# A change to a kernel

A Trainium2 kernel in raw Bass. Each change is traced through the code before it is run; then its result is given, and at the end why.

## The inputs

From the reference program:

~~~python
D_MODEL = 2048
BATCH = 1
SEQ = 512
DEPTH = 2
MIX_WIDTH = D_MODEL
EPS = 1e-6
BLOCK = 128
NEG = -1e30
SWA_WIDTH = MIX_WIDTH // 2
SWA_HEAD_DIM = 64
SWA_Q_HEADS = SWA_WIDTH // SWA_HEAD_DIM
SWA_KV_HEADS = 2
SWA_GROUP = SWA_Q_HEADS // SWA_KV_HEADS
WINDOW = 128
MLA_WIDTH = MIX_WIDTH - SWA_WIDTH
MLA_V_DIM = 128
MLA_HEADS = MLA_WIDTH // MLA_V_DIM
MLA_NOPE_DIM = 128
MLA_ROPE_DIM = 64
MLA_QK_DIM = MLA_NOPE_DIM + MLA_ROPE_DIM
Q_LORA_RANK = 384
KV_LORA_RANK = 256
ROPE_THETA = 10000.0
A_Q = SWA_Q_HEADS * SWA_HEAD_DIM
A_KV = SWA_KV_HEADS * SWA_HEAD_DIM
A_GATE = SWA_WIDTH
B_GATE = MLA_WIDTH
IN_WIDTH = A_Q + 2 * A_KV + A_GATE + Q_LORA_RANK + KV_LORA_RANK + MLA_ROPE_DIM + B_GATE
DEPTH_2 = 1
N_META = 16
SB_HEADS = 8
SB_HEAD_DIM = D_MODEL // 16
SB_WIDTH = SB_HEADS * SB_HEAD_DIM
POOL_WINDOWS = (2, 4, 8, 16)
POOL_GROUPS = len(POOL_WINDOWS)
POOL_WIDTH = D_MODEL // 2
POOL_GROUP_DIM = POOL_WIDTH // POOL_GROUPS
Q_BLOCK = 128
RMS_EPS = 1e-6
def setup_inputs(seed=0):
    out = dict(first_inputs(seed))
    for name, value in second_inputs(seed + 1).items():
        if name != "x":
            out[name + "_2"] = value
    return out
def setup_inputs(seed=0):
    import zlib
    import numpy as np
    out = dict(_drawn_inputs(seed))
    spreads = {}
    factors = {'attn_norm_g': 6.916,
     'swa_sinks': 3.745,
     'q_a_norm_g': 8.0,
     'kv_a_norm_g': 8.0,
     'meta_tokens_2': 4.388,
     'norm_gain_2': 5.622,
     'final_gain_2': 2.845}
    for name, (base, spread) in spreads.items():
        noise = np.random.default_rng([zlib.crc32(name.encode()), seed]).standard_normal(out[name].shape)
        drawn = base * np.exp(spread * noise) if base else spread * noise
        out[name] = __import__('jax').numpy.asarray(drawn.astype(out[name].dtype))
    for name, factor in factors.items():
        out[name] = (out[name] * factor).astype(out[name].dtype)
    return out
~~~

## The kernel

This version passes the check below. Parts that the changes do not touch are left out, as marked.

~~~python
from contextlib import ExitStack
import concourse.bass as bass
from concourse import mybir
import numpy as np
P = 128
D = 2048
T = 512
KT = D // P
NB = T // P
META = 16
TM = T + META
SWA_GROUPS = 4
MLA_HEADS = 8
ROPE = 64
SB_HEADS = 8
POOL_WINDOWS = (2, 4, 8, 16)
EPS = 1e-6
RAW = 2
RING = 3
MASKED = -1e30
SWA_SCALE = 64.0 ** -0.5
MLA_SCALE = 192.0 ** -0.5
SB_SCALE = 128.0 ** -0.5
C_KA, C_GA, C_CQ, C_CKV, C_KR, C_GB = 1024, 1280, 2304, 2688, 2944, 3008
C2_U, C2_GP, C2_MA, C2_MP = 4096, 5120, 6144, 8192
ALU = mybir.AluOpType
ACT = mybir.ActivationFunctionType
F32 = mybir.dt.float32
F32R = mybir.dt.float32r
AX_X = mybir.AxisListType.X
SCORE_AT = {"swa": (0, 128, 384, 640), "mla": (0, 128, 384, 768), "sb": (0, 144, 416, 816)}
PT_AT = {"swa": (0, 256, 512, 768), "mla": (0, 512, 896, 1152), "sb": (0, 512, 896, 1152)}
PT_COLS = {"swa": 896, "mla": 1280, "sb": 1280}
SB_COLS = 1344
EARLY_READS = {"mla0": range(5), "mla1": range(2), "swa": (0, 1), "sb": (0, 1, 2)}
def plan_groups():
    groups = []
    def group(kind, l, i, ktiles, outs, **more):
        groups.append({**dict(kind=kind, l=l, i=i, chunks=[ktiles[a:a + 2] for a in range(0, len(ktiles), 2)],
                              outs=outs, banks=(0, 1, 2, 3)), **more})
    full = list(range(KT))
    for l in range(2):
        group("cq", l, 0, full, ["cq0", "cq1", "cq2", "kr"])
        group("ckv", l, 0, full, ["ckv0", "ckv1", "k", "v"])
        for i in range(SWA_GROUPS):
            group("swa", l, i, full, ["q0", "q1", "g0", "g1"])
        for i in range(2):
            group("gb", l, i, full, ["g0", "g1", "g2", "g3"])
        for h in range(0, MLA_HEADS, 2):
            group("mla0", l, h // 2, [], ["qn", "qr both", "kn", "v both, half the tokens", "v, other half"],
                  banks=(0, 1, 2, 3, 0))
            group("mla1", l, h // 2, [], ["qn", "kn"], banks=(2, 3))
        for i in range(4):
            group("wo", l, i, full, ["x0", "x1", "x2", "x3"])
    for h in range(SB_HEADS):
        group("sb", 2, h, full, ["q", "k", "v", "g"])
    for i in range(4):
        group("pool", 2, i, full, ["u0", "u1", "g0", "g1"])
    for i in range(8):
        group("mix", 2, i, full, ["a0", "a1", "p0", "p1"])
        group("up", 2, i, list(range(8)), ["a0", "a1", "p0", "p1"])
    for i in range(4):
        group("wo", 2, i, full, ["x0", "x1", "x2", "x3"])
    return groups
def plan_steps():
    groups = plan_groups()
# ... lines 67 to 69 left out
    def chunk(g, what, kts):
        chunks.append((g, what, kts))
        return len(chunks) - 1
    def later(gap, *step):
        rank = {"values": 1, "hi": 2, "output": 2, "read": 3, "mla_norm": 4, "gate_log": 5, "x_rest": 6}.get(step[0], 0)
        waiting.append((slot[0] + gap, rank, number[0], step))
        number[0] += 1
    def product(n, a, m, first, last):
        kind = groups[n]["kind"]
        steps.append(("mm", n, a, m, first, last))
        if last and m in EARLY_READS.get(kind, ()):
            if kind in ("mla0", "mla1"):
                if m < 3:
                    steps.append(("hi", n, m))
                else:
                    later(5 - m, "hi", n, m)
            lag = {1: 1, 3: 3, 4: 2}.get(m) if kind == "mla0" else None
            if lag is None:
                steps.append(("read", n, m))
            else:
                later(lag, "read", n, m)
        slot[0] += 1
        for item in sorted(w for w in waiting if w[0] <= slot[0]):
            steps.append(item[3])
            waiting.remove(item)
    def head(kind, l, h, e, gaps):
        j = len(heads)
        heads.append(dict(kind=kind, l=l, h=h, e=e, j=j))
        for gap, name in gaps:
            later(gap, name, j)
# ... lines 100 to 107 left out
    for n, g in enumerate(groups):
        kind, l, i = g["kind"], g["l"], g["i"]
        if kind == "cq" or (kind == "sb" and i == 0):
            later(26 if n == 0 else 12, "sum_x", l)
        if kind in ("mla0", "mla1"):
# ... lines 113 to 122 left out
        else:
            last = len(g["chunks"]) - 1
            for c, kts in enumerate(g["chunks"]):
                a = chunk(n, kind, kts)
                for m in range(4):
                    product(n, a, m, c == 0, c == last)
                if kind in ("sb", "pool"):
                    steps.append(("meta", n, a, c))
                if kind == "gb" and i == 1 and c == 2:
                    steps.append(("fetch_latents", l, a))
                if kind == "mix" and i == 7 and c < 7:
                    steps.append(("fetch_merged", a, c))
# ... lines 135 to 140 left out
        if kind not in ("mla0", "mla1"):
# ... lines 142 to 150 left out
        if kind == "ckv":
            later(8, "norm_latent", l, 1)
            later(22, "swa_values", l)
        if kind == "swa":
            for k in range(4):
                at = 1 + 7 * k
                head("swa", l, 2 * i + k // 2, k % 2, [(at, "swa_scores"), (at + 5, "transpose"), (at + 7, "values")])
        if kind == "mla0":
            head("mla", l, 2 * i, 0, [(1, "mla_scores"), (1, "mla_norm"), (4, "transpose"), (7, "values"),
                                      (10, "output")])
# ... lines 161 to 163 left out
        if kind in ("sb", "pool"):
# ... lines 165 to 169 left out
        if kind == "pool":
            later(4, "pool", n)
        if kind in ("swa", "gb", "sb", "pool", "mix"):
            at = (4, 7, 10) if kind == "swa" else (2, 4, 6)
            for k in range(4 if kind == "gb" and i == 1 else 1):
                if kind == "gb" and i == 1:
                    at = ((4, 7, 9), (11, 13, 15), (22, 28, 30), (32, 38, 40))[k]
# ... lines 177 to 181 left out
    for at, step in enumerate(steps):
# ... lines 183 to 191 left out
def hybrid_program(nc, a, out):
    groups = plan_groups()
# ... lines 194 to 196 left out
    for gi, g in enumerate(groups):
# ... lines 198 to 204 left out
    for step in steps:
        if step[0] in ("mm", "meta"):
# ... lines 207 to 214 left out
    for c, (gi, what, kts) in enumerate(chunks):
        if what != "pool_w":
            group_done[gi] = chunk_done[c]
    def tile(kind, l, i, m):
        return tile_no[group_at[kind, l, i], m]
# ... lines 220 to 225 left out
    first_sb = next(h["j"] for h in heads if h["kind"] == "sb")
    y_count = {(h["kind"], h["l"], h["h"]): h["y0"] + 1 for h in heads}
    x_scr = [nc.dram_tensor(f"x_scr{l}", (D, T), F32, kind="Internal").ap() for l in range(2)]
    latent_scr = nc.dram_tensor("latent_scr", (2, P, 6 * 2 * T), F32, kind="Internal").ap()
    merged_scr = nc.dram_tensor("merged_scr", (KT, P, 2 * T), F32, kind="Internal").ap()
    with ExitStack() as ctx:
        def sb(name, shape, dt=F32):
            return ctx.enter_context(nc.sbuf_tensor(name, shape, dt))
        def sem(name):
            return ctx.enter_context(nc.semaphore(name))
        act_in = sb("act_in", [P, KT, 2, T], F32R)
        mixed_at = nc.sbuf_base
        mixed = sb("mixed", [P, KT, 2, T], F32R)
# ... lines 239 to 244 left out
        probs = sb("probs", [P, SB_COLS])
        probs2 = sb("probs2", [P, SB_COLS])
        buf = sb("buf", [P, 4, T])
        tmp, gate = buf[:, 0:2, :], buf[:, 2:4, :]
# ... lines 249 to 269 left out
        bank = [ctx.enter_context(nc.psum_tensor(f"bank{i}", [P, T], F32)) for i in range(4)]
        work = [ctx.enter_context(nc.psum_tensor(f"work{i}", [P, T], F32)) for i in range(3)]
        o_bank = ctx.enter_context(nc.psum_tensor("o_bank", [P, T], F32))
        G_ATTN = (0, 16)
        G_NORM2, G_FINAL1, G_FINAL2, G_BOTH = 32, 48, 64, 80
        G_LATENT = ((96, 99), (101, 104))
        G_POOL = 106
        a_flat = act_in[:, :, :, :].rearrange("p k s t -> p (k s t)")
        def latent(i):
            return act_in[:, i, :, :]
        kr_mla = act_in[:, 5, :, :]
        def qn_mla(h):
            return act_in[:, 6 + h % 2, :, :]
        def kn_mla(h):
            return act_in[:, 8 + h % 2, :, :]
        def qr_mla(pair):
            return act_in[:, 10 + pair % 2, :, :]
        def v_mla(pair):
            at = (12 + 2 * (pair % 2)) * 2 * T
            return a_flat[:, at:at + 4 * T].rearrange("p (s b c) -> p s b c", s=2, b=NB)
        def mla_dst(g, m):
            if g["kind"] == "mla1":
                return (qn_mla, kn_mla)[m](1)
            if m < 3:
                return (qn_mla(0), qr_mla(g["i"]), kn_mla(0))[m]
            return v_mla(g["i"])[:, :, 2 * (m - 3):2 * (m - 3) + 2, :].rearrange("p s b c -> p s (b c)")
        y_flat = mixed[:, 8:16, :, :].rearrange("p k s t -> p (k s t)")
        k_swa = y_flat[:, 6144:7168].rearrange("p (s t) -> p s t", s=2)
        v_swa = y_flat[:, 0:1536].rearrange("p (s b c) -> p s b c", s=2, b=NB)
        k_sb = y_flat[:, 0:2 * TM].rearrange("p (s t) -> p s t", s=2)
        q_sb = y_flat[:, 1056:2080].rearrange("p (s t) -> p s t", s=2)
# ... lines 301 to 305 left out
        def x_slot(m):
            return (probs, probs2)[m % 4 // 2][:, T * (m % 2):T * (m % 2) + T]
        def root_buf(n):
            return gate[:, 1, 0:META] if n == META else probs2[:, T:T + n]
        causal, strict = gate[:, 0, 0:P], gate[:, 0, P:2 * P]
        meta = gate[:, 0, 2 * P:2 * P + KT * META].rearrange("p (k t) -> p k t", k=KT)
        def gate_views(gi, part):
            kind = groups[gi]["kind"]
            if kind == "sb":
                return [(gate[:, 0:1, :], tmp[:, 0:1, :])]
            if kind == "gb" and groups[gi]["i"] == 1:
                return [(buf[:, part:part + 1, :], (acc, acc2, sq, r_x)[part][:, :].unsqueeze(1))]
            if kind in ("mix", "gb"):
                return [(buf[:, 2 * k:2 * k + 2, :], mix_gate(k)) for k in range(2)]
            return [(gate[:, :, :], tmp[:, :, :])]
        def mix_gate(k):
            return (probs, probs2)[k][:, 0:2 * T].rearrange("p (k t) -> p k t", k=2)
# ... lines 323 to 327 left out
        tile_ready = sem("tile_ready")
# ... lines 329 to 345 left out
        v_seq = sem("v_seq")
        s_seq = sem("s_seq")
# ... lines 348 to 358 left out
        gate_in = sem("gate_in")
# ... lines 360 to 374 left out
        def score_bank(kind, i):
            if kind == "sb":
                return (work[1][:, 0:128], work[1][:, 128:384], work[2][:, 0:384], work[1][:, :])[i]
            return (work[0][:, 0:128], work[0][:, 128:384], work[1][:, 0:384], work[2][:, :])[i]
        def turn_bank(kind, b):
            return work[((1, 2, 1) if kind == "sb" else (1, 2, 0))[b]]
        def turn_banks(kind, name):
            return {"swa": (0, 1), "mla": (0, 1, 2), "sb": (0, 1) if name == "transpose" else (2,)}[kind]
        LATENTS = 6 * 2 * T
        const_loads = [(a["ident"], ident[:, :]), (a["ones"], ones[:, :]),
                       (a["delta"], delta[:, :]), (a["cos"], cos[:, :]), (a["sin"], sin[:, :]),
                       (a["causal"], causal), (a["strict"], strict),
# ... lines 387 to 389 left out
        N_CONST = len(const_loads)
        def sq_count(k):
            return k + max(0, min(k - 2 * KT, KT))
        def x_source(l, m):
            src = a["xT"] if l == 0 else x_scr[l - 1]
            return src[m * P:(m + 1) * P, :]
        def pieces(c):
# ... lines 397 to 399 left out
            nk, k0 = len(kts), kts[0]
            def rows(w, c0, width):
                return w[k0 * P:(k0 + nk) * P, c0:c0 + width].rearrange("(k p) c -> p k c", p=P)
            if what == "q_b":
# ... lines 404 to 446 left out
        def width(c):
            what = chunks[c][1]
            if groups[chunks[c][0]]["kind"] == "mla1":
                return 128
            return {"q_b": 256, "kv_b": 384, "pool_w": 256}.get(what, 512)
        def n_k(c):
            return 2 if chunks[c][1] == "pool_w" else len(chunks[c][2])
# ... lines 454 to 458 left out
        def _(sp):
            x_reads = [0]
            def load_x(l, m):
                k = x_reads[0]
                if k >= 4:
                    sp.wait_ge(x_read, k - 3)
                if l > 0:
                    sp.wait_ge(x_saved[m % 4], 16 * (KT // 4 * (l - 1) + m // 4 + 1))
                sp.dma_start(x_slot(m), x_source(l, m)).then_inc(x_landed[m % 4], 16)
                x_reads[0] += 1
            sp.dma_start(gains[:, :], a["gains"]).then_inc(gains_in, 16)
            def load_chunk(c):
                if c >= RAW:
                    sp.wait_ge(lo_ready, c - RAW + 1)
                nk = n_k(c)
                for at, src in pieces(c):
                    dst = w_raw[:, c % RAW, 0:nk, at[0]:at[1]]
                    if len(at) == 3:
                        dst = w_raw[at[2]:at[2] + 64, c % RAW, 0:nk, at[0]:at[1]]
                    sp.dma_start(dst, src).then_inc(raw_landed[c % RAW], 16)
            for step in steps:
# ... lines 480 to 486 left out
                elif step[0] == "x_fetch":
# ... lines 488 to 491 left out
                    elif i == 0:
                        sp.wait_ge(tile_ready, tile("up", 2, 7, 3) + 1)
                    for mm in range(4):
                        load_x(l, 4 * i + mm)
                elif step[0] == "fetch_latents":
                    l, c = step[1:]
                    sp.wait_ge(mm_done, chunk_done[c])
                    sp.wait_ge(lat_saved, 16 * (l + 1))
                    sp.dma_start(a_flat[:, 0:LATENTS].bitcast(F32), latent_scr[l]).then_inc(lat_fetched, 16)
                elif step[0] == "fetch_merged":
                    c, k = step[1:]
# ... lines 503 to 513 left out
        def _(act):
            seq, asks, asked_gates = [0], [0], [0]
            def link(ins):
                ins.then_inc(s_seq, 1)
                seq[0] += 1
                act.wait_ge(s_seq, seq[0])
            def asked():
                asks[0] += 1
                act.wait_ge(to_act, asks[0])
            def root_of(n, src):
                asked()
                act.activation(root_buf(n), src[:, 0:n], ACT.Sqrt).then_inc(from_act, 1)
                nc.scalar.preload_act_table_set("natural_log_exp_and_others")
            def gates(gi, part, second):
                views = gate_views(gi, part)
                asked_gates[0] += 1
                act.wait_ge(gate_in, asked_gates[0])
                if not second:
                    for func, scale, bias in ((ACT.Abs, 1.0, 0.0), (ACT.Exp, -1.0, 0.0),
# ... lines 533 to 544 left out
            def split_hi(c):
                act.wait_ge(raw_landed[c % RAW], landed_count[c])
                if c >= RING:
                    act.wait_ge(mm_done, chunk_done[c - RING])
                nk, w = n_k(c), width(c)
                src, dst = w_raw[:, c % RAW, 0:nk, 0:w], w_hi[:, c % RING, 0:nk, 0:w]
                if chunks[c][1] == "swa":
                    src = src.rearrange("p k (x a j c) -> p (k x) a j c", x=2, a=2, j=2)
                    dst = dst.rearrange("p k (x j a c) -> p (k x) a j c", x=2, a=2, j=2)
                    act.activation(dst[:, :, 0], src[:, :, 0], ACT.Copy)
                    src, dst = src[:, :, 1], dst[:, :, 1]
                act.activation(dst, src, ACT.Copy).then_inc(hi_ready, 1)
# ... lines 557 to 581 left out
            for step in steps:
# ... lines 583 to 602 left out
                elif name == "norm_latent":
# ... lines 604 to 607 left out
                    act.wait_ge(latents_ready, l + 1)
                    act.dma_start(latent_scr[l], y_flat[:, 0:LATENTS].bitcast(F32)).then_inc(lat_saved, 16)
                elif name == "evac":
                    g = groups[step[1]]
                    kind, l, i = g["kind"], g["l"], g["i"]
                    if kind == "up" and i < 7:
                        act.wait_ge(tile_ready, tile_no[step[1], 3] + 1)
                        act.dma_start(merged_scr[2 * i:2 * i + 2].rearrange("k p t -> p k t"),
                                      merged[:, :, :, :].rearrange("p k s t -> p k (s t)").bitcast(F32)
# ... lines 617 to 660 left out
                elif name == "sb_exp":
                    asked()
                    act.activation(probs[:, :], probs[:, :], ACT.Exp).then_inc(probs_ready, 1)
                elif name in ("transpose", "transpose2"):
                    h = heads[step[1]]
# ... lines 666 to 676 left out
        def _(pool):
            for c in range(len(chunks)):
# ... lines 679 to 683 left out
                if chunks[c][1] == "swa":
# ... lines 685 to 688 left out
                    raw, hi, lo = raw[:, :, 1], hi[:, :, 1], lo[:, :, 1]
                nc.gpsimd.tensor_tensor(lo, raw, hi, ALU.subtract).then_inc(lo_ready, 1)
        @block.tensor
        def _(pe):
            sums, metas, folds = [0], [0], [0]
            def three(dst, lhs, rhs, start, stop, skip=False):
                pe.matmul(dst, lhs[0], rhs[0], start=start, stop=False, skip_group_check=skip)
                pe.matmul(dst, lhs[0], rhs[1], start=False, stop=False, skip_group_check=skip)
                return pe.matmul(dst, lhs[1], rhs[0], start=False, stop=stop, skip_group_check=skip)
            def partition_sum(src, n):
                pe.wait_ge(sum_in, sums[0] + 1)
                if sums[0] > 0:
                    pe.wait_ge(sum_read, sums[0])
                pe.matmul(work[1][:, 0:n], ones[:, :], src, start=True, stop=True).then_inc(sum_out, 1)
                sums[0] += 1
            def wait_operands(gi, m, kt):
# ... lines 705 to 710 left out
                if (kind == "cq" and l > 0) or (kind == "sb" and i == 0):
                    pe.wait_ge(tile_ready, tile("wo", l - 1, kt // 4, kt % 4) + 1)
                if kind == "mla0" and kt == 0 and i == 0:
                    pe.wait_ge(lat_fetched, 16 * (l + 1))
                if kind == "wo" and l < 2 and i == 0:
                    pe.wait_ge(y_done, y_count["swa", l, kt] if kt < 8 else y_count["mla", l, kt - 8])
                if kind == "up" and i == 0 and kt == 0:
                    pe.wait_ge(y_done, ys)
                    pe.wait_ge(pool_done, 4)
                if kind == "wo" and l == 2 and i == 0:
                    if kt < 14:
                        pe.wait_ge(merged_back[kt // 2], 16)
                    else:
                        pe.wait_ge(tile_ready, tile("up", 2, 7, 3) + 1)
            def product(gi, c, m, first, last):
                g = groups[gi]
                kind, l, i = g["kind"], g["l"], g["i"]
                what, kts = chunks[c][1:]
                if first and bank_before[gi, m] is not None:
                    pe.wait_ge(bank_free, bank_before[gi, m] + 1)
                pe.wait_ge(lo_ready, c + 1)
                hi, lo = w_hi[:, c % RING], w_lo[:, c % RING]
                for kk, kt in enumerate(kts):
                    wait_operands(gi, m, kt)
                    start, stop = first and kk == 0, last and kk == len(kts) - 1
                    if kind == "mla0" and m >= 3:
                        x = latent(3 + kt)
                        for b in range(2):
                            tokens = slice((2 * (m - 3) + b) * P, (2 * (m - 3) + b + 1) * P)
                            ins = three(bank[g["banks"][m]][:, 256 * b:256 * b + 256], (x[:, 0, tokens], x[:, 1, tokens]),
                                        (hi[:, kk, 128:384], lo[:, kk, 128:384]),
                                        start and b == 0, stop and b == 1, skip=True)
                        continue
                    if kind in ("mla0", "mla1"):
                        cols = (128, 256) if kind == "mla0" and m == 1 else (0, 128)
                        x = latent(kt if what == "q_b" else 3 + kt)
                    else:
                        cols = (128 * m, 128 * m + 128)
                        if kind == "up":
                            x = mixed[:, kt + 8 * (m // 2)]
                        elif kind == "wo" and l < 2:
                            x = mixed[:, kt]
                        else:
                            x = act_in[:, kt]
                    ins = three(bank[g["banks"][m]][:, :],
                                (hi[:, kk, cols[0]:cols[1]], lo[:, kk, cols[0]:cols[1]]),
                                (x[:, 0, :], x[:, 1, :]), start, stop)
                ins.then_inc(mm_done, 1)
# ... lines 759 to 773 left out
            def y_before(g):
                return heads[first_sb + g["i"]]["y0"] if g["kind"] == "sb" else ys
            def scores_free(h):
                if h["turn0"]:
                    pe.wait_ge(pt_lo, h["turn0"])
                pe.wait_ge(sum_read, sums[0])
            for step in steps:
# ... lines 781 to 812 left out
                elif name == "swa_values":
                    pe.wait_ge(sum_read, sums[0])
                    pe.wait_ge(tile_ready, tile("ckv", step[1], 0, 3) + 1)
                    for b in range(NB):
                        ins = pe.transpose(work[1][:, b * P:(b + 1) * P], gate[:, 0, b * P:(b + 1) * P], ident[:, :])
                    ins.then_inc(v_turned, 1)
                elif name == "swa_scores":
                    h = heads[step[1]]
                    t, e = h["h"], h["e"]
                    scores_free(h)
                    pe.wait_ge(v_ready, h["l"] + 1)
                    pe.wait_ge(tile_ready, tile("swa", h["l"], t // 2, t % 2) + 1)
                    rows = slice(64 * e, 64 * e + 64)
                    for i in range(NB):
                        k0 = max(0, (i - 1) * P)
                        w = (i + 1) * P - k0
                        dst = (work[0][:, 0:128], work[0][:, 128:384], work[1][:, 0:256], work[1][:, 256:512])[i]
                        q = mixed[rows, t, :, i * P:(i + 1) * P]
                        k = k_swa[rows, :, k0:k0 + w]
                        ins = three(dst, (q[:, 0], q[:, 1]), (k[:, 0], k[:, 1]), True, True)
                        if i % 2:
                            ins.then_inc(scored, 1)
                elif name in ("mla_scores", "sb_scores", "sb_scores2"):
# ... lines 836 to 838 left out
                    if sbk:
                        pe.wait_ge(tile_ready, tile("sb", 2, h["h"], 1) + 1)
                    elif h["h"] % 2:
                        pe.wait_ge(tile_ready, tile("mla1", h["l"], h["h"] // 2, 1) + 1)
                    else:
                        pe.wait_ge(tile_ready, tile("mla0", h["l"], h["h"] // 2, 2) + 1)
                    if sbk:
                        pe.wait_ge(v_ready, 2 + h["h"] + 1)
# ... lines 847 to 849 left out
                    for i in {"mla_scores": range(NB), "sb_scores": range(3), "sb_scores2": (3,)}[name]:
# ... lines 851 to 859 left out
                            ins = pe.matmul(dst, q[:, 1], k[:, 0], start=False, stop=True)
                        else:
                            qn, kn = qn_mla(h["h"]), kn_mla(h["h"])
                            e = ROPE * (h["h"] % 2)
                            qr, kr = qr_mla(h["h"] // 2)[e:e + ROPE], kr_mla[e:e + ROPE]
                            three(dst, (qn[:, 0, blk], qn[:, 1, blk]), (kn[:, 0, 0:w], kn[:, 1, 0:w]), True, False)
                            pe.matmul(dst[:, w - P:w], ident_r[:, :], mask, start=False, stop=False)
                            ins = three(dst, (qr[:, 0, blk], qr[:, 1, blk]), (kr[:, 0, 0:w], kr[:, 1, 0:w]),
                                        False, True)
                        if sbk and i == 1:
                            for b in range(NB):
                                qb = slice(b * P, (b + 1) * P)
# ... lines 872 to 876 left out
                elif name == "sb_values":
                    h = heads[step[1]]
                    scores_free(h)
                    pe.wait_ge(tile_ready, tile("sb", 2, h["h"], 2) + 1)
                    for b in range(NB):
                        ins = pe.transpose(work[1][:, b * P:(b + 1) * P], gate[:, 1, b * P:(b + 1) * P], ident[:, :])
# ... lines 883 to 909 left out
                elif name == "values":
                    h = heads[step[1]]
                    kind, l = h["kind"], h["l"]
                    pe.wait_ge(pt_lo, h["turn0"] + {"swa": 2, "mla": 3, "sb": 4}[kind])
                    if h["y0"] and h["e"] == 0:
                        pe.wait_ge(y_done, h["y0"])
                    if kind == "swa":
                        pe.wait_ge(v_ready, l + 1)
                    if kind == "mla":
                        pe.wait_ge(tile_ready, tile("mla0", l, h["h"] // 2, 4) + 1)
                    if kind == "sb":
                        pe.wait_ge(v_ready, 2 + h["h"] + 1)
# ... lines 922 to 950 left out
                elif name == "finish":
# ... lines 952 to 962 left out
                    pe.wait_ge(roots_ready, 1)
                    pe.matmul(work[2][:, :], ones[:, :], r_x[:, :], start=True, stop=True).then_inc(roots_spread, 1)
        @block.vector
        def _(v):
            seq, got, sums, metas, vts, gates, his = [0], [0], [0], [0], [0], [0], [0]
            def link(ins):
                ins.then_inc(v_seq, 1)
                seq[0] += 1
                v.wait_ge(v_seq, seq[0])
            def ask(ins):
                ins.then_inc(to_act, 1)
            def answer():
                got[0] += 1
                v.wait_ge(from_act, got[0])
            def split(dst, src):
                link(v.tensor_copy(dst[:, 0], src))
                return v.tensor_tensor(dst[:, 1], src, dst[:, 0].bitcast(F32), ALU.subtract)
            def inverse_root(m, n):
                root = root_buf(n)
                signal(to_act)
                answer()
                link(v.reciprocal(root, root))
                link(v.tensor_tensor(m, m, root, ALU.mult))
                link(v.tensor_tensor(m, m, root, ALU.mult))
                link(v.tensor_scalar(m, m, -0.5, 1.5, ALU.mult, ALU.add))
                link(v.tensor_tensor(m, m, root, ALU.mult))
            def read_sum(dst, width, n=T):
                v.wait_ge(sum_out, sums[0] + 1)
                v.tensor_scalar(dst, work[1][:, 0:n], 1.0 / width, EPS, ALU.mult, ALU.add).then_inc(sum_read, 1)
                sums[0] += 1
                v.wait_ge(sum_read, sums[0])
                inverse_root(dst, n)
            def full(gi, m):
                v.wait_ge(mm_done, tile_done[gi, m])
            def write_rotated(dst, swapped, c):
                link(v.tensor_tensor(swapped, swapped, sin[:, :], ALU.mult))
                link(v.tensor_tensor(c, c, swapped, ALU.add))
                link(split(dst, c))
            def gate_answer():
                gates[0] += 1
                v.wait_ge(gate_out, gates[0])
            def add_square(first, dst, k_sq):
                v.wait_ge(x_squared, k_sq + 1)
                if first:
                    v.tensor_copy(dst, sq[:, :]).then_inc(x_sq, 1)
                else:
                    v.tensor_tensor(dst, dst, sq[:, :], ALU.add).then_inc(x_sq, 1)
                v.wait_ge(x_sq, k_sq + 1)
            def lo_of_x(l, m, src, k):
                gcol = (G_ATTN[0], G_ATTN[1], G_BOTH)[l + 1] + m
                v.wait_ge(x_hi, k + 1)
                return v.scalar_tensor_tensor(act_in[:, m, 1, :], src, gains[:, gcol:gcol + 1],
                                              act_in[:, m, 0, :].bitcast(F32), ALU.mult, ALU.subtract)
# ... lines 1016 to 1049 left out
            def signal(s):
                v.sem_inc(s, 1)
            def evac(gi):
                g = groups[gi]
                kind, l, i = g["kind"], g["l"], g["i"]
                if kind == "wo":
                    evac_x(gi, g)
                    return
                def scaled(m, dst):
                    full(gi, m)
                    v.tensor_tensor(dst, bank[m][:, :], r_x[:, :], ALU.mult).then_inc(bank_free, 1)
                def bank_read(m):
                    v.wait_ge(bank_free, tile_no[gi, m] + 1)
# ... lines 1063 to 1065 left out
                if kind == "cq":
# ... lines 1067 to 1081 left out
                        ins = v.tensor_copy(swapped[p0:p0 + 32, :], kr[q0:q0 + 32, :])
                    link(ins)
                    link(v.tensor_tensor(kr, kr, cos[:, :], ALU.mult))
                    write_rotated(y_flat[:, 5 * 2 * T:6 * 2 * T].rearrange("p (s t) -> p s t", s=2),
                                  swapped, kr)
                elif kind == "ckv":
                    for m in range(2):
                        scaled(m, probs[:, T * m:T * m + T])
# ... lines 1090 to 1092 left out
                    link(v.tensor_tensor(acc2[:, :], probs[:, 0:T], probs[:, 0:T], ALU.mult))
                    link(v.tensor_tensor(sq[:, :], probs[:, T:2 * T], probs[:, T:2 * T], ALU.mult))
                    v.tensor_tensor(acc2[:, :], acc2[:, :], sq[:, :], ALU.add).then_inc(sum_in, 1)
                    link(split(k_swa, tmp[:, 0, :]))
                elif kind == "swa":
                    for m in range(2):
                        scaled(2 + m, gate[:, m, :])
                    bank_read(3)
                    signal(tile_ready)
                    signal(tile_ready)
                    signal(gate_in)
                    return
                elif kind == "gb":
                    for m in range(4):
# ... lines 1107 to 1143 left out
            def read_mla(gi, m):
# ... lines 1145 to 1148 left out
                if g["kind"] == "mla0" and m == 1:
                    c, swapped = probs2[:, 0:T], probs2[:, T:2 * T]
                    v.tensor_tensor(c, src[:, :], cos[:, :], ALU.mult).then_inc(bank_free, 1)
                    v.wait_ge(bank_free, tile_no[gi, m] + 1)
                    write_rotated(dst, swapped, c)
                else:
                    v.tensor_tensor(dst[:, 1], src[:, :], dst[:, 0].bitcast(F32), ALU.subtract).then_inc(bank_free, 1)
                    v.wait_ge(bank_free, tile_no[gi, m] + 1)
                signal(tile_ready)
            def read(gi, m):
                g = groups[gi]
                kind, i = g["kind"], g["i"]
                if kind in ("mla0", "mla1"):
                    read_mla(gi, m)
                    return
                if kind == "sb" and i == 0 and m == 0:
                    for s in range(4):
                        v.wait_ge(x_saved[s], 16 * (KT // 4) * 2)
                full(gi, m)
                dst = gate[:, 1, :] if m == 2 else tmp[:, m, :]
                v.tensor_tensor(dst, bank[m][:, :], r_x[:, :], ALU.mult).then_inc(bank_free, 1)
                v.wait_ge(bank_free, tile_no[gi, m] + 1)
                if m < 2:
                    hi_lo = mixed[:, 2 * i + m] if kind == "swa" else (q_sb, k_sb[:, :, META:TM])[m]
                    link(split(hi_lo, dst))
                signal(tile_ready)
            def read_meta(gi):
                v.wait_ge(mm_done, group_done[gi])
                if metas[0] > 0:
                    v.wait_ge(folded, metas[0])
                v.tensor_copy(meta_out[:, :], work[0][0:2 * META, 0:256]).then_inc(meta_read, 1)
                metas[0] += 1
                v.wait_ge(meta_read, metas[0])
# ... lines 1182 to 1204 left out
            for step in steps:
# ... lines 1206 to 1226 left out
                    link(v.tensor_tensor(meta_in[:, :, 1, :], work_m, meta_in[:, :, 0, :].bitcast(F32), ALU.subtract))
                elif name == "read":
                    read(*step[1:])
                elif name == "gate_min":
                    gate_answer()
                    for x, b in gate_views(*step[1:]):
                        ins = v.scalar_tensor_tensor(b, x, 0.0, b, ALU.min, ALU.subtract)
                    ins.then_inc(gate_in, 1)
                elif name == "gate_mul":
                    gate_answer()
# ... lines 1237 to 1284 left out
                elif name == "swa_values":
                    l = step[1]
                    v.wait_ge(lat_saved, 16 * (l + 1))
                    vts[0] += 1
                    v.wait_ge(v_turned, vts[0])
                    link(v.memset(v_swa[:, :, :, 64:128].bitcast(F32), 0.0))
                    src = work[1][:, :].rearrange("p (b a c) -> p b a c", b=NB, a=2)
# ... lines 1292 to 1297 left out
                elif name == "meta_kv":
# ... lines 1299 to 1301 left out
                    v.tensor_tensor(vm_sb[:, 1], o_bank[0:META, P:2 * P], vm_sb[:, 0].bitcast(F32),
                                    ALU.subtract).then_inc(fold_read, 1)
                    v.wait_ge(fold_read, metas[0])
                    signal(meta_kv_ready)
# ... lines 1306 to 1310 left out
                elif name == "swa_scores":
# ... lines 1312 to 1325 left out
                    link(v.tensor_reduce(stat[:, 0, 1:4], later3, AX_X, ALU.max))
                    ask(v.tensor_scalar(stat[:, 1, :], stat[:, 0, :], sinks8[:, l, no:no + 1], -SWA_SCALE,
                                        ALU.max, ALU.mult))
                    answer()
                    link(v.tensor_tensor(stat[:, 4, :], stat[:, 2, :], stat[:, 3, :], ALU.add))
                    link(v.reciprocal(stat[:, 5, :], stat[:, 4, :]))
                    link(v.tensor_scalar(probs[:, 0:128], probs[:, 0:128], stat[:, 5, 0:1], None, ALU.mult))
                    link(v.tensor_tensor(later3, later3, stat[:, 5, 1:4].unsqueeze(2).to_broadcast([P, 3, 256]),
# ... lines 1334 to 1360 left out
                        link(v.tensor_scalar(probs[:, at:at + P * (i + 1)], score_bank("sb", i), SB_SCALE, None, ALU.mult))
# ... lines 1362 to 1373 left out
                elif name in ("transpose", "transpose2"):
                    h = heads[step[1]]
                    kind = h["kind"]
                    for b in turn_banks(kind, name):
                        lo, hi_ = T * b, min(T * b + T, PT_COLS[kind])
                        v.wait_ge(pt_hi, h["turn0"] + b + 1)
                        v.tensor_tensor(pt[:, 1, lo:hi_], turn_bank(kind, b)[:, 0:hi_ - lo],
                                        pt[:, 0, lo:hi_].bitcast(F32), ALU.subtract).then_inc(pt_lo, 1)
                    if name == "transpose2":
                        v.wait_ge(pt_hi, h["turn0"] + 4)
                        v.tensor_tensor(ptm_sb[:, 1, :], o_bank[0:META, :], ptm_sb[:, 0, :].bitcast(F32),
                                        ALU.subtract).then_inc(pt_lo, 1)
                elif name == "output" or (name == "values" and heads[step[1]]["kind"] != "mla"):
                    h = heads[step[1]]
# ... lines 1388 to 1429 left out
def kernel(**inputs):
# ... lines 1431 to 1435 left out
    def columns(v):
        return _np.asarray(v).reshape(-1, P).T
# ... lines 1438 to 1463 left out
    a = {n: nc.dram_tensor(f"in_{n}", v.shape, _mybir.dt.from_np(v.dtype), kind="ExternalInput").ap()
         for n, v in arrays.items()}
    out = nc.dram_tensor("outT", (D, T), _mybir.dt.float32, kind="ExternalOutput").ap()
# ... lines 1467 to 1470 left out
~~~

## The check

Each version is built for the chip and then run in the instruction-level simulator with its race detector on. The run must end, and the outputs must be finite and agree with the reference within bounds. A version can fail by a data race, a semaphore race, a deadlock, NaN or inf, wrong values, a read of memory that it has not written, or a refusal by the build. The simulator fills memory that was never written with NaN and refuses most reads of bytes that still belong to an earlier tile.

## Change 1, to the kernel above

~~~diff
--- before.py
+++ after.py
@@ -32,7 +32,7 @@
 PT_AT = {"swa": (0, 256, 512, 768), "mla": (0, 512, 896, 1152), "sb": (0, 512, 896, 1152)}
 PT_COLS = {"swa": 896, "mla": 1280, "sb": 1280}
 SB_COLS = 1344
-EARLY_READS = {"mla0": range(5), "mla1": range(2), "swa": (0, 1), "sb": (0, 1, 2)}
+EARLY_READS = {"mla0": range(5), "mla1": range(2), "swa": (0,), "sb": (0, 1, 2)}
 def plan_groups():
     groups = []
     def group(kind, l, i, ktiles, outs, **more):
@@ -128,7 +128,7 @@
                     product(n, a, m, c == 0, c == last)
                 if kind in ("sb", "pool"):
                     steps.append(("meta", n, a, c))
-                if kind == "gb" and i == 1 and c == 2:
+                if kind == "gb" and i == 1 and c == 3:
                     steps.append(("fetch_latents", l, a))
                 if kind == "mix" and i == 7 and c < 7:
                     steps.append(("fetch_merged", a, c))
@@ -152,9 +152,12 @@
             later(8, "norm_latent", l, 1)
             later(22, "swa_values", l)
         if kind == "swa":
+            later(2, "q_split", n)
             for k in range(4):
-                at = 1 + 7 * k
-                head("swa", l, 2 * i + k // 2, k % 2, [(at, "swa_scores"), (at + 5, "transpose"), (at + 7, "values")])
+                at = (1, 9, 16, 23)[k]
+                turn = at + (6 if k == 0 else 5)
+                head("swa", l, 2 * i + k // 2, k % 2, [(at, "swa_scores"), (at + 2, "swa_norm"), (turn, "transpose"),
+                                                       (turn + 2, "values")])
         if kind == "mla0":
             head("mla", l, 2 * i, 0, [(1, "mla_scores"), (1, "mla_norm"), (4, "transpose"), (7, "values"),
                                       (10, "output")])
@@ -226,7 +229,7 @@
     first_sb = next(h["j"] for h in heads if h["kind"] == "sb")
     y_count = {(h["kind"], h["l"], h["h"]): h["y0"] + 1 for h in heads}
     x_scr = [nc.dram_tensor(f"x_scr{l}", (D, T), F32, kind="Internal").ap() for l in range(2)]
-    latent_scr = nc.dram_tensor("latent_scr", (2, P, 6 * 2 * T), F32, kind="Internal").ap()
+    latent_scr = nc.dram_tensor("latent_scr", (2, P, 13 * T), F32, kind="Internal").ap()
     merged_scr = nc.dram_tensor("merged_scr", (KT, P, 2 * T), F32, kind="Internal").ap()
     with ExitStack() as ctx:
         def sb(name, shape, dt=F32):
@@ -277,13 +280,13 @@
         a_flat = act_in[:, :, :, :].rearrange("p k s t -> p (k s t)")
         def latent(i):
             return act_in[:, i, :, :]
-        kr_mla = act_in[:, 5, :, :]
+        kr_hi, kr_lo = act_in[:, 5, 0, :], (act_in[:, 5, 1, :], act_in[:, 6, 0, :])
         def qn_mla(h):
-            return act_in[:, 6 + h % 2, :, :]
+            return act_in[:, 7 + h % 2, :, :]
         def kn_mla(h):
-            return act_in[:, 8 + h % 2, :, :]
-        def qr_mla(pair):
-            return act_in[:, 10 + pair % 2, :, :]
+            return act_in[:, 9 + h % 2, :, :]
+        def qr_mla(e):
+            return act_in[:, 11, e, :]
         def v_mla(pair):
             at = (12 + 2 * (pair % 2)) * 2 * T
             return a_flat[:, at:at + 4 * T].rearrange("p (s b c) -> p s b c", s=2, b=NB)
@@ -291,10 +294,11 @@
             if g["kind"] == "mla1":
                 return (qn_mla, kn_mla)[m](1)
             if m < 3:
-                return (qn_mla(0), qr_mla(g["i"]), kn_mla(0))[m]
+                return (qn_mla(0), None, kn_mla(0))[m]
             return v_mla(g["i"])[:, :, 2 * (m - 3):2 * (m - 3) + 2, :].rearrange("p s b c -> p s (b c)")
         y_flat = mixed[:, 8:16, :, :].rearrange("p k s t -> p (k s t)")
-        k_swa = y_flat[:, 6144:7168].rearrange("p (s t) -> p s t", s=2)
+        kr_new = y_flat[:, 5 * 2 * T:5 * 2 * T + 3 * T].rearrange("p (n t) -> p n t", n=3)
+        k_swa = y_flat[:, 2048:4096].rearrange("p (e s t) -> p e s t", e=2, s=2)
         v_swa = y_flat[:, 0:1536].rearrange("p (s b c) -> p s b c", s=2, b=NB)
         k_sb = y_flat[:, 0:2 * TM].rearrange("p (s t) -> p s t", s=2)
         q_sb = y_flat[:, 1056:2080].rearrange("p (s t) -> p s t", s=2)
@@ -380,7 +384,7 @@
             return work[((1, 2, 1) if kind == "sb" else (1, 2, 0))[b]]
         def turn_banks(kind, name):
             return {"swa": (0, 1), "mla": (0, 1, 2), "sb": (0, 1) if name == "transpose" else (2,)}[kind]
-        LATENTS = 6 * 2 * T
+        LATENTS = 13 * T
         const_loads = [(a["ident"], ident[:, :]), (a["ones"], ones[:, :]),
                        (a["delta"], delta[:, :]), (a["cos"], cos[:, :]), (a["sin"], sin[:, :]),
                        (a["causal"], causal), (a["strict"], strict),
@@ -822,14 +826,13 @@
                     scores_free(h)
                     pe.wait_ge(v_ready, h["l"] + 1)
                     pe.wait_ge(tile_ready, tile("swa", h["l"], t // 2, t % 2) + 1)
-                    rows = slice(64 * e, 64 * e + 64)
                     for i in range(NB):
                         k0 = max(0, (i - 1) * P)
                         w = (i + 1) * P - k0
                         dst = (work[0][:, 0:128], work[0][:, 128:384], work[1][:, 0:256], work[1][:, 256:512])[i]
-                        q = mixed[rows, t, :, i * P:(i + 1) * P]
-                        k = k_swa[rows, :, k0:k0 + w]
-                        ins = three(dst, (q[:, 0], q[:, 1]), (k[:, 0], k[:, 1]), True, True)
+                        q = mixed[:, t, e, i * P:(i + 1) * P]
+                        pe.matmul(dst, q, k_swa[:, e, 0, k0:k0 + w], start=True, stop=False)
+                        ins = pe.matmul(dst, q, k_swa[:, e, 1, k0:k0 + w], start=False, stop=True)
                         if i % 2:
                             ins.then_inc(scored, 1)
                 elif name in ("mla_scores", "sb_scores", "sb_scores2"):
@@ -860,12 +863,11 @@
                             ins = pe.matmul(dst, q[:, 1], k[:, 0], start=False, stop=True)
                         else:
                             qn, kn = qn_mla(h["h"]), kn_mla(h["h"])
-                            e = ROPE * (h["h"] % 2)
-                            qr, kr = qr_mla(h["h"] // 2)[e:e + ROPE], kr_mla[e:e + ROPE]
+                            e = h["h"] % 2
                             three(dst, (qn[:, 0, blk], qn[:, 1, blk]), (kn[:, 0, 0:w], kn[:, 1, 0:w]), True, False)
                             pe.matmul(dst[:, w - P:w], ident_r[:, :], mask, start=False, stop=False)
-                            ins = three(dst, (qr[:, 0, blk], qr[:, 1, blk]), (kr[:, 0, 0:w], kr[:, 1, 0:w]),
-                                        False, True)
+                            pe.matmul(dst, qr_mla(e)[:, blk], kr_hi[:, 0:w], start=False, stop=False)
+                            ins = pe.matmul(dst, qr_mla(e)[:, blk], kr_lo[e][:, 0:w], start=False, stop=True)
                         if sbk and i == 1:
                             for b in range(NB):
                                 qb = slice(b * P, (b + 1) * P)
@@ -992,12 +994,13 @@
                 sums[0] += 1
                 v.wait_ge(sum_read, sums[0])
                 inverse_root(dst, n)
+            def head_rows(e):
+                return slice(64 * e, 64 * e + 64)
             def full(gi, m):
                 v.wait_ge(mm_done, tile_done[gi, m])
-            def write_rotated(dst, swapped, c):
+            def rotate(swapped, c):
                 link(v.tensor_tensor(swapped, swapped, sin[:, :], ALU.mult))
                 link(v.tensor_tensor(c, c, swapped, ALU.add))
-                link(split(dst, c))
             def gate_answer():
                 gates[0] += 1
                 v.wait_ge(gate_out, gates[0])
@@ -1082,8 +1085,15 @@
                         ins = v.tensor_copy(swapped[p0:p0 + 32, :], kr[q0:q0 + 32, :])
                     link(ins)
                     link(v.tensor_tensor(kr, kr, cos[:, :], ALU.mult))
-                    write_rotated(y_flat[:, 5 * 2 * T:6 * 2 * T].rearrange("p (s t) -> p s t", s=2),
-                                  swapped, kr)
+                    rotate(swapped, kr)
+                    v.memset(kr_new[ROPE:P, 1, :].bitcast(F32), 0.0)
+                    v.memset(kr_new[0:ROPE, 2, :].bitcast(F32), 0.0)
+                    link(v.tensor_copy(kr_new[:, 0, :], kr))
+                    for e in range(2):
+                        rows = slice(ROPE * e, ROPE * e + ROPE)
+                        ins = v.tensor_tensor(kr_new[rows, 1 + e, :], kr[rows, :],
+                                              kr_new[rows, 0, :].bitcast(F32), ALU.subtract)
+                    link(ins)
                 elif kind == "ckv":
                     for m in range(2):
                         scaled(m, probs[:, T * m:T * m + T])
@@ -1093,13 +1103,11 @@
                     link(v.tensor_tensor(acc2[:, :], probs[:, 0:T], probs[:, 0:T], ALU.mult))
                     link(v.tensor_tensor(sq[:, :], probs[:, T:2 * T], probs[:, T:2 * T], ALU.mult))
                     v.tensor_tensor(acc2[:, :], acc2[:, :], sq[:, :], ALU.add).then_inc(sum_in, 1)
-                    link(split(k_swa, tmp[:, 0, :]))
                 elif kind == "swa":
+                    scaled(1, tmp[:, 1, :])
                     for m in range(2):
                         scaled(2 + m, gate[:, m, :])
                     bank_read(3)
-                    signal(tile_ready)
-                    signal(tile_ready)
                     signal(gate_in)
                     return
                 elif kind == "gb":
@@ -1150,7 +1158,15 @@
                     c, swapped = probs2[:, 0:T], probs2[:, T:2 * T]
                     v.tensor_tensor(c, src[:, :], cos[:, :], ALU.mult).then_inc(bank_free, 1)
                     v.wait_ge(bank_free, tile_no[gi, m] + 1)
-                    write_rotated(dst, swapped, c)
+                    rotate(swapped, c)
+                    for e in range(2):
+                        ins = v.tensor_copy(qr_mla(e)[ROPE * e:ROPE * e + ROPE, :], c[ROPE * e:ROPE * e + ROPE, :])
+                    link(ins)
+                    for e in range(2):
+                        own, other = slice(ROPE * e, ROPE * e + ROPE), slice(ROPE * (1 - e), ROPE * (1 - e) + ROPE)
+                        ins = v.tensor_tensor(qr_mla(e)[other, :], c[own, :], qr_mla(e)[own, :].bitcast(F32),
+                                              ALU.subtract)
+                    link(ins)
                 else:
                     v.tensor_tensor(dst[:, 1], src[:, :], dst[:, 0].bitcast(F32), ALU.subtract).then_inc(bank_free, 1)
                     v.wait_ge(bank_free, tile_no[gi, m] + 1)
@@ -1168,10 +1184,20 @@
                 dst = gate[:, 1, :] if m == 2 else tmp[:, m, :]
                 v.tensor_tensor(dst, bank[m][:, :], r_x[:, :], ALU.mult).then_inc(bank_free, 1)
                 v.wait_ge(bank_free, tile_no[gi, m] + 1)
-                if m < 2:
-                    hi_lo = mixed[:, 2 * i + m] if kind == "swa" else (q_sb, k_sb[:, :, META:TM])[m]
-                    link(split(hi_lo, dst))
+                if kind == "swa":
+                    query_split(gi, m)
+                elif m < 2:
+                    link(split((q_sb, k_sb[:, :, META:TM])[m], dst))
                 signal(tile_ready)
+            def query_split(gi, m):
+                q, src = mixed[:, 2 * groups[gi]["i"] + m], tmp[:, m, :]
+                for e in range(2):
+                    ins = v.tensor_copy(q[head_rows(e), e, :], src[head_rows(e), :])
+                link(ins)
+                for e in range(2):
+                    own, other = head_rows(e), head_rows(1 - e)
+                    ins = v.tensor_tensor(q[other, e, :], src[own, :], q[own, e, :].bitcast(F32), ALU.subtract)
+                link(ins)
             def read_meta(gi):
                 v.wait_ge(mm_done, group_done[gi])
                 if metas[0] > 0:
@@ -1227,6 +1253,10 @@
                     link(v.tensor_tensor(meta_in[:, :, 1, :], work_m, meta_in[:, :, 0, :].bitcast(F32), ALU.subtract))
                 elif name == "read":
                     read(*step[1:])
+                elif name == "q_split":
+                    query_split(step[1], 1)
+                    for m in range(3):
+                        signal(tile_ready)
                 elif name == "gate_min":
                     gate_answer()
                     for x, b in gate_views(*step[1:]):
@@ -1285,6 +1315,17 @@
                 elif name == "swa_values":
                     l = step[1]
                     v.wait_ge(lat_saved, 16 * (l + 1))
+                    k = tmp[:, 0, :]
+                    for e in range(2):
+                        own, other = head_rows(e), head_rows(1 - e)
+                        v.memset(k_swa[other, e, 1, :].bitcast(F32), 0.0)
+                        v.tensor_copy(k_swa[other, e, 0, :], k[own, :])
+                        ins = v.tensor_copy(k_swa[own, e, 0, :], k[own, :])
+                    link(ins)
+                    for e in range(2):
+                        own = head_rows(e)
+                        v.tensor_tensor(k_swa[own, e, 1, :], k[own, :], k_swa[own, e, 0, :].bitcast(F32),
+                                        ALU.subtract)
                     vts[0] += 1
                     v.wait_ge(v_turned, vts[0])
                     link(v.memset(v_swa[:, :, :, 64:128].bitcast(F32), 0.0))
@@ -1326,7 +1367,9 @@
                     link(v.tensor_reduce(stat[:, 0, 1:4], later3, AX_X, ALU.max))
                     ask(v.tensor_scalar(stat[:, 1, :], stat[:, 0, :], sinks8[:, l, no:no + 1], -SWA_SCALE,
                                         ALU.max, ALU.mult))
+                elif name == "swa_norm":
                     answer()
+                    later3 = probs[:, 128:896].rearrange("p (b k) -> p b k", b=3)
                     link(v.tensor_tensor(stat[:, 4, :], stat[:, 2, :], stat[:, 3, :], ALU.add))
                     link(v.reciprocal(stat[:, 5, :], stat[:, 4, :]))
                     link(v.tensor_scalar(probs[:, 0:128], probs[:, 0:128], stat[:, 5, 0:1], None, ALU.mult))
~~~

### Trace

1. Hunks in order.
 - `EARLY_READS["swa"]` drops m=1.
 - `fetch_latents` moves from gb chunk 2 to chunk 3.
 - New steps `q_split` (gap 2) and `swa_norm` (at+2); head gaps become 1, 9, 16, 23.
 - `latent_scr` and `LATENTS` grow from 12·T to 13·T.
 - `act_in` slots for kr, qn, kn and qr move; qr loses its pair buffer.
 - `kr_new` is added; `k_swa` moves to y_flat 2048:4096.
 - The swa and mla rope scores use packed operands, two matmuls instead of three.
 - `write_rotated` becomes `rotate`; the cq evacuation builds `kr_new`.
 - The ckv evacuation loses the k split; the swa evacuation gains `scaled(1, tmp[:, 1, :])` and loses two `tile_ready` signals.
 - `read_mla` m=1 packs qr; `read` calls `query_split` for m=0; `q_split` handles m=1 and signals `tile_ready` three times.
 - `swa_values` builds `k_swa`; the vector `swa_scores` is cut in two at `answer()`.

2. Is the swa packing algebraically right? `query_split` puts hi(q) in rows own and q−hi in rows other of `q[:, e]`. `k_swa[:, e, 0]` holds hi(k) in both halves, and `k_swa[:, e, 1]` holds lo(k) in own and 0.0 in other. The first matmul gives qhi·khi + qlo·khi, the second qhi·klo. This is the old three-term sum. For e=0, own is 0:64 and other 64:128; for e=1 they swap. All 128 rows are written.

3. Is the rope packing right? `kr_new` spans 5120:6656, and 13·512 = 6656, so the save covers it exactly. Refetched, these are act_in (5,0), (5,1), (6,0), matching `kr_hi` and `kr_lo`. Index 1 has rows 0:64 low and 64:128 zero; index 2 is the mirror. The old code took both halves of kr at `e:e + ROPE`, so both halves carry the key. qn is at 7–8, kn at 9–10, qr at 11 and v from 12: no overlap.

4. Does fetching the latents after c=3 clear act_in? 6656 elements reach into kt=6. Chunk 3 holds kt 6 and 7, and `sp.wait_ge(mm_done, chunk_done[c])` waits for it. At c=2 kt 6 would still be needed, so the move is what closes this.

5. Are the new vector operands legal? Each new `tensor_tensor` has both SBUF inputs on the same rows (`src[own]`, `q[own]`; `c[own]`, `qr[own]`) and only the output on the other half. The Trainium skill's warning concerns two SBUF inputs that start in different quadrants, which does not occur here. The `kr_new` subtraction likewise uses one `rows` slice.

6. Does `k_swa` survive? y_flat 2048:4096 lies inside the latents, so its writes must follow the save: `v.wait_ge(lat_saved, 16 * (l + 1))` precedes them. The source `tmp[:, 0, :]` must live from the ckv evacuation to gap 22; the next `read` of swa m=0 falls on the 29th product of 32. v_swa ends at 1536, below 2048. The wait in `norm_latent` is partly left out.

7. Do the `tile_ready` counts still add up? A swa group has four tiles: `read` of m=0 signals one and `q_split` signals three. Head k=0 needs tile 0 only. Heads k=2 and 3 need tile 1, at gaps 16 and 23, after q_split at 2. `bank_free` is incremented for tiles 0, 1, 2, 3 in order. No deadlock there.

8. qr has a single buffer now: does pair i+1's write meet head 1 of pair i? The mla1 head gaps are left out, so the order of those scores against the next m=1 product cannot be settled. It stays open.

9. Who else touches `tmp[:, 1, :]` between its new write and its new read? The evacuation does
 `scaled(1, tmp[:, 1, :])`, then `scaled(2 + m, gate[:, m, :])`, `bank_read(3)`, `signal(gate_in)`.
 Two slots later `q_split` reads `src = tmp[:, m, :]` with m=1, twice: for the copies and for the subtractions.
 `gate_views` for kind swa falls to its last line, `return [(gate[:, :, :], tmp[:, :, :])]`, so x is gate and b is all of tmp, column 1 included. The vector's `gate_min` forms `b = min(x, 0) - b`, so the Abs/Exp chain on the scalar engine must have put its result in b, i.e. in tmp.

10. What holds that chain back? The printed entry of `gates` is `asked_gates[0] += 1` and `act.wait_ge(gate_in, asked_gates[0])`. For the first pass this is met by the evacuation's `signal(gate_in)`. Earlier, both query splits lay in `read`, ahead of the evacuation, so that signal covered all reads of tmp. Now the signal comes before q_split. The rest of `gates` (533–544) is partly left out.

11. Could another chain order them? Group i=0, by hand. Vector: evacuation (gate_in), slot 1 `swa_scores` ending in `ask(...)`, slot 2 `q_split`, slot 3 `swa_norm` with `answer()`. Scalar: slot 1 `asked()` and the exponentials, weight splits, slot 4 the gate pass. The ask is issued before q_split, and `answer()` makes the vector engine wait for the scalar engine, not the reverse. `split_hi` waits on `raw_landed` and `mm_done`; next-group products wait on `bank_free`, already given by the evacuation, and on `lo_ready`. The three `tile_ready` signals of q_split are first awaited for head k=2 at gap 16, and transposes of head 0 come at gap 7. Nothing at slots 2 to 4 carries q_split's completion to the scalar engine. Step order is shared by the programs but is not order between engines: the Trainium skill's architecture page says the engines run independently and synchronize only through semaphores.

12. So the scalar engine's Abs into `tmp[:, 1, :]` and the vector engine's reads of the same bytes are unordered. It recurs in every swa group. If the write won, half the queries would be wrong as well, but the unordered pair is met first.

13. Remaining place: splitting off `swa_norm`. Head 1 has scores at 9 and norm at 11, with gate multiply near 10 on a separate semaphore (`gate_out`), so `from_act` counts stay paired. `later3` is rebuilt under its own name. Closed.

14. Weighing: packing, layout and counts hold; the single qr buffer is unresolved. The early `signal(gate_in)` with the late read of `tmp[:, 1, :]` is unordered by every printed line, in the first swa group already. The forecast is a data race, with the left-out lines of `gates` as the only escape.

Verdict before the run: it fails with a data race (chance of passing: 17 in 100).

### Result

The version failed with a data race.

~~~text
RaceCondition: Single-core race (core 0)
WRITE(buf) without proper synchronization with prior op READ(buf) which is DVE instruction #137, but this WRITE is only synchronized with DVE instructions through #134.
Prior Instruction I-21957 : DVE TensorTensor wait:S[v_seq]>=82 out=[dt.float32r@mixed_set+1049600:[[16384, 64], [1, 512]]] in=[dt.float32@buf_set+512:[[2048, 64], [1, 512]], dt.float32@mixed_set+1024:[[16384, 64], [1, 512]]] op=AluOpType.subtract 
Current Instruction I-2020 : ACT Activation wait:S[gate_in]>=1 out=[dt.float32@buf_set:[[2048, 128], [1, 1024]]] in=[dt.float32@buf_set+1024:[[2048, 128], [1, 1024]], 0, 1, 0] func=ActivationFunctionType.Abs  update:S[s_seq]++1
~~~

## Trying a fix

Steps 9 to 12 found this fault. DVE #137 is the `subtract` of `query_split`, reading `buf_set+512`, that is `tmp[:, 1, :]`; ACT I-2020 is the `Abs` over `tmp`, which waits for `S[gate_in]>=1` and is synchronized with DVE only through #134. The repair must release the gate pass after `q_split`'s linked reads.

~~~diff
--- before.py
+++ after.py
@@ -1109,5 +1109,4 @@
                         scaled(2 + m, gate[:, m, :])
                     bank_read(3)
-                    signal(gate_in)
                     return
                 elif kind == "gb":
@@ -1256,4 +1255,5 @@
                 elif name == "q_split":
                     query_split(step[1], 1)
+                    signal(gate_in)
                     for m in range(3):
                         signal(tile_ready)
~~~

The last `link` in `query_split` completes its reads before `signal(gate_in)`, so the `Abs` now follows them. Each swa group still gives one increment there, before the later increment of `gate_min`, so the counts hold. `q_split` at slot 2 needs nothing from the gate pass, likely at slot 4, so no cycle arises. The single qr buffer of step 8, hidden so far by the early stop, is the main remaining risk. Chance of passing: 77 in 100.

The patched version passed the check.

The run confirms that `signal(gate_in)` after `query_split(step[1], 1)` orders the split's reads before the gate pass, though the patched version was not run on a chip. This cures the fault and keeps the change. It gives up only the overlap of the gate pass with the split. Neither edit was tested alone. The single qr buffer, which the forecast feared, was accepted by the checker.

## Why change 1 failed

The rule is that a write which overwrites a buffer must be ordered after the earlier reads of it, and the Trainium skill's architecture page gives semaphores as the engines' only order. Before the change, `read` finished both splits through `link` before the evacuation signalled.

A chip could overwrite queries still being read, since that page calls unsynced concurrent access a real hazard.

The trace in hindsight. The right cause was reached before the run. Steps 9 to 11 decided it.

Step 5 is false in "only the output on the other half" for the `k_swa` subtraction in `swa_values`, which writes `k_swa[own, e, 1, :]`, the rows of its inputs. The conclusion on quadrants stands.

Steps 9 and 11 rested in part on left-out lines for where the evacuation and the gate pass stand in the step order. The doubt in step 8 was not settled from the printed lines; the patched version leaves qr single, and the checker accepts it there.

To carry over. When a read of a shared buffer is moved to a later step, check that some chain of semaphores still orders another engine's overwrite of that buffer after the moved read has completed.
